# A change to a kernel

A Trainium2 kernel in Tile. Each change is traced through the code before it is run; then its result is given, and at the end why.

## The inputs

From the reference program:

~~~python
D_MODEL = 1024
BATCH = 1
SEQ = 256
DEPTH = 2
CTX_LEN = 256
GRID_W = 64
CONV_DIM = 512
CONV_K = 31
NA_HEADS = 8
HEAD_DIM = 64
NA_DIM = NA_HEADS * HEAD_DIM
NA_KH_MAX = 8
NA_KW = 16
ROPE_THETA = 10000.0
FFN_DIM = 2816
FFN_CONV_K = 3
N_BRANCH = 2
EPS = 1e-6
GLU_END = 2 * CONV_DIM
QKV_END = GLU_END + 3 * NA_DIM
IN_DIM = QKV_END + N_BRANCH * D_MODEL
N_MIXERS = 2
SB_HEADS = 16
SB_HEAD_DIM = D_MODEL // SB_HEADS
Q_BLOCK = 128
D_RNN = (D_MODEL * 5) // 4
LRU_BLOCKS = 10
LRU_BLOCK_W = D_RNN // LRU_BLOCKS
CONV_W = 4
LRU_C = 8.0
D_FF = ((8 * D_MODEL // 3 + 127) // 128) * 128
N_SUB = 3
MACARON_W = 0.5
N_SB_LAYERS = (DEPTH + 1) // 2
N_LRU_LAYERS = DEPTH // 2
_drawn_inputs = setup_inputs
def setup_inputs(seed=0):
    out = dict(first_inputs(seed))
    for name, value in second_inputs(seed + 1).items():
        if name != "x":
            out[name + "_2"] = value
    return out
def setup_inputs(seed=0):
    import zlib
    import numpy as np
    out = dict(_drawn_inputs(seed))
    spreads = {}
    factors = {'norm1_g': 8.0,
     'conv_dw_b': 6.096,
     'conv_ln_g': 8.0,
     'conv_ln_b': 8.0,
     'na_rpb': 8.0,
     'norm2_g': 5.443,
     'ffn_dw_b': 4.849,
     'lru_b_r_2': 7.524,
     'lru_b_i_2': 3.331,
     'final_norm_g_2': 2.803}
    for name, (base, spread) in spreads.items():
        noise = np.random.default_rng([zlib.crc32(name.encode()), seed]).standard_normal(out[name].shape)
        drawn = base * np.exp(spread * noise) if base else spread * noise
        out[name] = jnp.asarray(drawn.astype(out[name].dtype))
    for name, factor in factors.items():
        out[name] = (out[name] * factor).astype(out[name].dtype)
    return out
~~~

## The kernel

This version passes the check below. Parts that the changes do not touch are left out, as marked.

~~~python
import math
from contextlib import ExitStack
import numpy as np
import concourse.bass as bass
import concourse.tile as tile
from concourse import mybir
from concourse._compat import with_exitstack
F32 = mybir.dt.float32
F32R = mybir.dt.float32r
AF = mybir.ActivationFunctionType
ALU = mybir.AluOpType
AX = mybir.AxisListType
P = 128
D = 1024
T = 256
KD = 8
# ... lines 17 to 21 left out
RNN = 1280
KR = 10
EPS = 1e-6
NEG = -1.0e30
N_HALVES = 562
FILL_NS = 15000
# ... lines 28 to 33 stand in the diff
PA0 = 0
PV0 = 200
C_ID, C_ONE, C_R, C_U, C_TRI, C_COS, C_SIN = 0, 128, 256, 384, 512, 640, 896
NC_COLS = 1152
_VEC = [
    ("c", 8), ("c_ctx", 8), ("c_2", 8),
    ("b_ada", 96), ("mod_b", 144),
    ("norm1_g", 16), ("norm2_g", 16), ("final_norm_g", 8),
    ("norm_g_2", 48), ("final_norm_g_2", 8),
# ... lines 43 to 48 left out
for _n, _w in _VEC:
    VO[_n] = _o
    _o += _w
# ... lines 52 to 58 stand in the diff
        self.pos = 0
        self.order = []
        self.raw = {}
# ... lines 62 to 64 left out
        self.n_split = 0
        self.heads = {}
    def load_to(self, i):
        while self.n_load <= min(i, N_HALVES - 1):
            t = self.pr.tile([P, 1024], F32, tag="raw", name="raw")
            self.nc.sync.dma_start(out=t, in_=self.dram[self.n_load])
            self.raw[self.n_load] = t
            self.n_load += 1
    def head_to(self, i):
        while self.n_head <= min(i, N_HALVES - 1):
            self.load_to(self.n_head)
            h = self.ph.tile([P, 1024], F32R, tag="whi", name="whi", bufs=4)
            if self.on_dve and self.n_head % self.on_dve == 0:
                self.nc.vector.tensor_copy(h, self.raw[self.n_head])
            else:
                self.nc.scalar.copy(h, self.raw[self.n_head])
            self.heads[self.n_head] = h
# ... lines 82 to 88 stand in the diff
            self.nc.vector.tensor_tensor(l, r, h.bitcast(F32), op=ALU.subtract)
            self.hl[self.n_split] = (h, l)
            self.n_split += 1
            self.load_to(self.n_split + self.AHEAD_LOAD - 1)
# ... lines 93 to 99 stand in the diff
        self.order.append((key, r0, c0, n))
        self.pos += n
        s = slice(o * P, (o + n) * P)
        return h[:, s], l[:, s]
@with_exitstack
def two_block_kernel(ctx: ExitStack, tc: tile.TileContext, order, xT_d, ctxT_d, wst, mv0, mv, vec_d, cst_d, rpb_d, wri_d, out_d):
    nc = tc.nc
    V, S, PE, G = nc.vector, nc.scalar, nc.tensor, nc.gpsimd
    one = ctx.enter_context(tc.tile_pool(name="one", bufs=1))
    praw = ctx.enter_context(tc.tile_pool(name="praw", bufs=3))
    phl = ctx.enter_context(tc.tile_pool(name="phl", bufs=3))
    pada = ctx.enter_context(tc.tile_pool(name="pada", bufs=4))
# ... lines 112 to 114 left out
    pslot = ctx.enter_context(tc.tile_pool(name="pslot", bufs=1))
    pps = ctx.enter_context(tc.tile_pool(name="pps", bufs=5, space=bass.MemoryType.PSUM))
    cst = one.tile([P, NC_COLS], F32, name="cst")
    vec = one.tile([P, NV_COLS], F32, name="vec")
    xT = one.tile([P, KD, 2 * T], F32, name="xT")
    csil = one.tile([P, 24], F32, name="csil")
    crep = one.tile([P, 2, KD, 2, 16], F32, name="crep")
    mod = one.tile([P, 30 + 12, KD], F32, name="mod")
    eps_c = one.tile([P, 1], F32, name="eps_c")
    am = one.tile([P, 16, KD], F32, name="am")
    ident, ones = cst[:, C_ID:C_ID + P], cst[:, C_ONE:C_ONE + P]
    rmat, umat = cst[:, C_R:C_R + P], cst[:, C_U:C_U + P]
    cos_t, sin_t = cst[:, C_COS:C_COS + T], cst[:, C_SIN:C_SIN + T]
    def vcol(name, i, n=1):
        return vec[:, VO[name] + i:VO[name] + i + n]
    class Slots:
        def __init__(self, first, w, dt=F32):
            self.first, self.w, self.dt, self.t = first, w, dt, {}
# ... lines 133 to 146 left out
    def tmp(w=512, dt=F32):
        return ptmp.tile([P, 512], dt, tag="tmp", name="tmp")[:, :w]
    def psum():
        return pps.tile([P, 512], F32, tag="ps", name="ps")
    def po():
        return pps.tile([P, 512], F32, tag="po", name="po", bufs=1)
    ssq = one.tile([P, 2 * T], F32, name="ssq")
    rstd = one.tile([P, 2 * T], F32, name="rstd")
    h_hi = one.tile([P, KD, 2 * T + 2], F32R, name="h_hi")
    h_lo = one.tile([P, KD, 2 * T], F32R, name="h_lo")
    W = Weights(nc, praw, phl, wst)
# ... lines 158 to 179 left out
    def first_load(c):
        for k in range(KD):
            n = c * KD + k
            if n < 4:
                if n == 0:
                    first_tiles["wide"] = wide()
                t = first_tiles["wide"][:, 512 * n:512 * n + 512]
            elif n < 28:
                t = pslot.tile([P, 512], F32, tag=f"s{n - 4}", name=f"s{n - 4}")
            else:
                if n % 2 == 0:
                    first_tiles["ada"] = pada.tile([P, 1024], F32, tag="ada", name="ada")
                t = first_tiles["ada"][:, 512 * (n % 2):512 * (n % 2) + 512]
            nc.sync.dma_start(out=t, in_=mv0[c, k])
            first_tiles[c, k] = t
    def first_product(c):
        q = pps.tile([P, 512], F32, tag="mv", name="mv", bufs=2)
        for k in range(KD):
            r = 32 * (k % 4)
            PE.matmul(
                q[r:r + 32, :], lhsT=crep[:, 0, k].rearrange("p a b -> p (a b)"),
                rhs=first_tiles.pop((c, k)), start=k < 4, stop=k >= 4,
            )
        rows = pada.tile([P, 512], F32, tag="rows", name="rows", bufs=1)
        S.copy(rows, q)
        return rows
    def first_finish(c, rows):
        q = psum()
        for j in range(4):
            PE.transpose(q[:, j * P:j * P + P], rows[:, j * P:j * P + P], ident)
        cols = slice(2 * c, 2 * c + 2)
        b = vcol("b_ada", 0, 16).rearrange("p (s k) -> p s k", s=2)[:, :, cols]
        for v, slot in ((0, 0), (1, 30)):
            m = mod[:, slot:slot + 2, cols]
            V.tensor_reduce(
                m, q.rearrange("p (s k e x) -> p s k e x", s=2, k=2, e=4)[:, :, :, :, 16 * v], axis=AX.X, op=ALU.add
            )
            V.tensor_tensor(m, m, b, op=ALU.add)
            V.scalar_tensor_tensor(
                am[:, v, cols], m[:, 1], 1.0, vcol("norm1_g", 2 * c, 2), op0=ALU.add, op1=ALU.mult
            )
    def first_norm():
        segs = [(0, T, am[:, 0], mod[:, 0]), (T, 2 * T, am[:, 1], mod[:, 30])]
        for c in range(4):
            tiles = norm_tiles(segs, range(2 * c, 2 * c + 2))
            next(tiles)
            yield
            next(tiles)
            yield
            next(tiles, None)
# ... lines 230 to 235 stand in the diff
            t = pada.tile([P, 1024], F32, tag="ada", name="ada")
            nc.sync.dma_start(out=t, in_=mv[g - 2, k])
            for h in range(2):
                ada_loaded[ada_next[0], h] = t[:, 512 * h:512 * h + 512]
            ada_next[0] += 1
    def matvec(g, cset, jobs):
        q = pps.tile([P, 512], F32, tag="mv", name="mv", bufs=2)
        for k in range(0, KD, 2):
            n = g * KD + k
            ada_load(n + 4)
            for e in range(2):
                for h in range(2):
                    r = 64 * h + 32 * e
                    PE.matmul(
                        q[r:r + 32, :], lhsT=crep[:, cset, k + e].rearrange("p a b -> p (a b)"),
                        rhs=ada_loaded.pop((n + e, h)), start=k == 0, stop=k == KD - 2,
                    )
            ada_load(n + 6)
            yield 900
        while fin:
            finalize()
        rows = pada.tile([P, 512], F32, tag="rows", name="rows", bufs=1)
        S.copy(rows, q)
        fin.append((g, rows, jobs))
    def finalize():
        g, rows, jobs = fin.pop(0)
        q = psum()
        for j in range(4):
            PE.transpose(q[:, j * P:j * P + P], rows[:, j * P:j * P + P], ident)
        qv = q.rearrange("p (j h e x) -> p h e j x", j=4, h=2, e=2)
        for v, slot, bcol in jobs:
            m = mod[:, slot, :].rearrange("p (h j) -> p h j", h=2)
            b = vec[:, bcol:bcol + KD].rearrange("p (h j) -> p h j", h=2)
            V.tensor_tensor(m, qv[:, :, 0, :, 16 * v], b, op=ALU.add)
            V.tensor_tensor(m, qv[:, :, 1, :, 16 * v], m, op=ALU.add)
# ... lines 271 to 282 left out
    def fill(steps):
        while steps > 0 and mvq:
            try:
                if next(mvq[0]):
                    steps -= 1
            except StopIteration:
                mvq.pop(0)
    hooks = []
# ... lines 291 to 293 left out
    def after(n, fn):
        deferred.append((now[0] + n, fn))
# ... lines 296 to 299 left out
    def finish_deferred():
        while deferred:
            now[0] += 1
            run_deferred()
    def tick(pe_ns):
# ... lines 305 to 308 left out
        if hooks:
            try:
                next(hooks[0])
            except StopIteration:
                hooks.pop(0)
        since[0] += pe_ns
        if since[0] > FILL_NS:
            since[0] -= FILL_NS
            fill(1)
    def drain_hooks():
        while hooks:
            tick(0)
    def need(*slots):
        for s in slots:
# ... lines 323 to 340 stand in the diff
        V.tensor_scalar(v, q, -0.5 / width, -0.5 * EPS, op0=ALU.mult, op1=ALU.add)
        V.tensor_tensor(t, y, y, op=ALU.mult)
        V.tensor_tensor(t, t, v, op=ALU.mult)
        V.scalar_tensor_tensor(y, t, 1.5, y, op0=ALU.add, op1=ALU.mult)
    def rstd_of(t0, t1, steps=3):
        n = t1 - t0
        fill(1)
        q = psum()
        PE.matmul(q[:, :n], lhsT=ones, rhs=ssq[:, t0:t1], start=True, stop=False)
# ... lines 350 to 355 stand in the diff
        g = norm_tiles(segs)
        lazy.extend([lambda: next(g, None)] * (KD + 1))
    def norm_tiles(segs, ks=range(KD)):
        rests = []
        def rest(k, t0, t1, hp, s):
            V.scalar_tensor_tensor(
                h_lo[:, k, t0:t1], hp, s, h_hi[:, k, t0:t1].bitcast(F32), op0=ALU.add, op1=ALU.subtract
            )
        for k in ks:
            for t0, t1, a, sh in segs:
                hp = tmp(t1 - t0)
                V.scalar_tensor_tensor(
                    hp, xT[:, k, t0:t1], a[:, k:k + 1], rstd[:, t0:t1], op0=ALU.mult, op1=ALU.mult
                )
                s = sh[:, k:k + 1]
                S.activation(h_hi[:, k, t0:t1], hp, AF.Identity, bias=s)
                if len(rests) == len(segs):
                    rest(*rests.pop(0))
                rests.append((k, t0, t1, hp, s))
            if k < ks[-1]:
                yield
        yield
        for r in rests:
# ... lines 379 to 398 stand in the diff
            PE.matmul(q[:, :T], lhsT=wh, rhs=h_lo[:, k, T:], start=False, stop=False)
            PE.matmul(q[:, :T + 2], lhsT=wl, rhs=h_hi[:, k, T:], start=False, stop=k == KD - 1)
        def late(q, r):
            b = psml.tile([P, 1], F32, tag="eb", name="eb")
            V.tensor_reduce(b, q[:, T:T + 2], axis=AX.X, op=ALU.add)
            V.tensor_tensor(r, q[:, :T], rstd[:, :T], op=ALU.mult)
            return b
        part = cols[:4]
# ... lines 407 to 414 stand in the diff
                mm(q, k, c)
        er = pbig.tile([P, 4, T], F32, tag="pt", name="pt")
        todo = [(c, er[:, i], late(q, er[:, i])) for i, (c, q) in enumerate(zip(part, qs))]
        now[0] += 1
        run_deferred()
        def evacs():
            for t in todo:
                evac(*t)
                yield
        hooks.append(evacs())
        for j, c in enumerate(cols[4:n_early]):
            q = psum()
            for k in range(KD):
                mm(q, k, c)
                if k % LE == 2 and lazy:
                    lazy.pop(0)()
            tick(2600)
            r = tmp(T)
# ... lines 433 to 439 stand in the diff
        return a
    def mm3(q, wb, rh, rl, start, stop):
        wh, wl = wb
        PE.matmul(q, lhsT=wh, rhs=rh, start=start, stop=False)
        PE.matmul(q, lhsT=wh, rhs=rl, start=False, stop=False)
        PE.matmul(q, lhsT=wl, rhs=rh, start=False, stop=stop)
    def proj(key, cols, ks, rhs, n, evac, pump_ns, r0=0, group=1):
        i = 0
        while i < len(cols):
            part = cols[i:i + group]
            i += len(part)
            ns = len(part) * len(ks) * 3 * n * 0.425
            qs = [psum() for _ in part]
            for j, k in enumerate(ks):
                for _ in range(2 if j == 0 else 1):
                    if lazy:
                        lazy.pop(0)()
                for q, c in zip(qs, part):
                    rh, rl = rhs(k)
                    mm3(q[:, :n], W.block(key, r0 + k * P, c), rh, rl, j == 0, j == len(ks) - 1)
                if group > 1 and not lazy:
                    pump(pump_ns * group / len(ks))
            if group == 1:
                pump(pump_ns)
            for c, q in zip(part, qs):
                evac(c, q)
            tick(ns)
            group = 1
    def hrhs(t0, t1):
        return lambda k: (h_hi[:, k, t0:t1], h_lo[:, k, t0:t1])
    def split_out(hi, lo, src):
        S.copy(hi, src)
# ... lines 472 to 478 stand in the diff
        key = ("w_in", l)
        upad = wide()[:, :4 * ns * UW].rearrange("p (i s t) -> p i s t", s=ns, t=UW)
        cacc = Slots(0, n_tok)
        qT, kT, vt = Slots(4, 512), Slots(8, 512), Slots(12, 512)
        a_hi, a_lo = Slots(16, n_tok, F32R), Slots(20, n_tok, F32R)
        c_hi, c_lo = Slots(12, n_tok, F32R), Slots(0, n_tok, F32R)
        m_st, m_lo, m_hi = Slots(4, n_tok), Slots(4 if l == 0 else 8, n_tok, F32R), Slots(16, n_tok, F32R)
        for z in (slice(0, CPAD), slice(CPAD + T, UW)):
# ... lines 487 to 498 stand in the diff
            )
            glu_done[0] += 1
        def conv_task():
            for i in range(0, 4, 2):
                while i + 2 > glu_done[0]:
                    yield 0
                for t in range(CK):
                    for j in (i, i + 1):
                        acc = seg_view(cacc[j], ns)
                        w = vcol("conv_dw", (l * CK + t) * 4 + j)
                        src = upad[:, j, :, t:t + T]
                        if t == 0:
                            S.activation(acc, src, AF.Identity, scale=w, bias=vcol("conv_dw_b", l * 4 + j))
                        else:
                            V.scalar_tensor_tensor(acc, src, w, acc, op0=ALU.mult, op1=ALU.add)
                            yield n_tok * 1.04 + 130
# ... lines 515 to 521 stand in the diff
            PE.matmul(rp[:, :T], lhsT=rmat, rhs=dst, start=True, stop=True)
            t1 = tmp(T)
            V.tensor_tensor(t1, rp[:, :T], sin_t, op=ALU.mult)
            t2 = tmp(T)
            V.tensor_tensor(t2, dst, cos_t, op=ALU.mult)
            V.tensor_tensor(dst, t1, t2, op=ALU.add)
        def q_evac(c, q):
            i = (c - 1024) // P
            S.activation(qT[i][:, :n_tok], q[:, :n_tok], AF.Copy, scale=0.125)
            hooks.append(rope(qT[i][:, :T]))
        def k_evac(c, q):
            i = (c - 1536) // P
# ... lines 534 to 539 stand in the diff
            for k in range(KD):
                wh, wl = W.block(key, k * P, 2048 + 256 * half, 2)
                for c in range(4):
                    tk = slice(P * c, P * c + P)
                    PE.matmul(qs[c][:, :T], lhsT=h_hi[:, k, tk], rhs=wh, start=k == 0, stop=False)
                    PE.matmul(qs[c][:, :T], lhsT=h_lo[:, k, tk], rhs=wh, start=False, stop=False)
                    PE.matmul(qs[c][:, :T], lhsT=h_hi[:, k, tk], rhs=wl, start=False, stop=k == KD - 1)
# ... lines 547 to 549 left out
            for c in range(4):
                S.copy(vt[c][:, 256 * half:256 * half + 256], qs[c][:, :T])
# ... lines 552 to 556 left out
        bias = {}
        def load_bias(n):
            if n < 8:
                tag = ("s18", "s22", "s19", "s23")[n % 4]
                bias[n] = pslot.tile([P, 512], F32, tag=tag, name=tag)
                _, i, qc = units[n]
                nc.sync.dma_start(
                    out=bias[n].rearrange("p (e t) -> p e t", e=2),
                    in_=rpb_d[l, 2 * i:2 * i + 2, qc].rearrange("e p t -> p e t"),
                )
        def scores(u):
            kind, i, qc = u
            tq = T * kind + P * qc
            qs = [po() if u in units[:2] else psum(), psum()]
# ... lines 571 to 592 left out
        def scale(u):
# ... lines 594 to 638 left out
        drain_hooks()
# ... lines 640 to 662 left out
        def conv_norm():
# ... lines 664 to 685 left out
            for i in range(4):
                V.tensor_tensor(cacc[i], cacc[i], rstd[:, :n_tok], op=ALU.mult)
            for i in range(4):
                t = tmp(n_tok)
                S.activation(t, cacc[i], AF.Silu,
                             scale=vcol("conv_ln_g", l * 4 + i), bias=vcol("conv_ln_b", l * 4 + i))
                sil.append(t)
            for i in range(4):
                if i % 2 == 0:
                    yield
                split_out(c_hi[i], c_lo[i], sil[i])
        sil = []
        first, second = Slots(24, n_tok), Slots(20, n_tok)
        gt = [first[j] if l == 1 or j < 4 else second[j - 4] for j in range(8)]
        hooks.append(conv_norm())
        def cv_evac(c, q):
            j = c // P
            t = tmp(n_tok)
            V.tensor_tensor(t, q[:, :n_tok], gt[j], op=ALU.mult)
            t2 = tmp(n_tok)
            V.tensor_tensor(t2, t, m_st[j], op=ALU.add)
            split_out(m_hi[j], m_lo[j], t2)
        proj(key, [2560 + P * j for j in range(8)], range(KD), hrhs(0, n_tok), n_tok, gate_evac, 0)
        drain_hooks()
        finish_deferred()
        proj(("w_conv_out", l), [P * j for j in range(8)], range(4),
             lambda k: (c_hi[k], c_lo[k]), n_tok, cv_evac, 0)
        finish_deferred()
        need(l * 6 + 2)
        if l == 1:
            need(9, 10)
            norm_early(mod[:, 10], mod[:, 9], vcol("norm2_g", 8, 8))
        gates = [(0, T, mod[:, l * 6 + 2])]
        if l == 0:
            gates.append((T, 2 * T, mod[:, 30 + 2]))
# ... lines 721 to 726 stand in the diff
                V.scalar_tensor_tensor(
                    xT[:, j, t0:t1], q[:, t0:t1], g[:, j:j + 1], xT[:, j, t0:t1], op0=ALU.mult, op1=ALU.add
# ... lines 729 to 734 stand in the diff
        n_tok = 2 * T if l == 0 else T
        ns = n_tok // T
        pz = 1500 if l == 0 else 600
        nk = 11 if l == 0 else 22
        ring = []
        def buffer():
            if l == 0:
                return tmp(n_tok)
            if not ring:
                wd = wide()
                ring.extend(wd[:, T * i:T * i + T] for i in range(8))
                more = Slots(22, T)
                ring.extend(more[i] for i in range(4))
            ring.append(ring.pop(0))
# ... lines 749 to 751 left out
        def up_evac(c, q, bias=None):
            nonlocal u_hi, u_lo
            i = c // P
            if bias is not None:
                V.tensor_scalar(q, q, bias, None, op0=ALU.add)
            w = [vcol("ffn_dw", (l * 3 + t) * 44 + i) for t in range(3)]
            t = buffer()
            S.activation(t, q[:, :n_tok], AF.Identity, scale=w[1], bias=vcol("ffn_dw_b", l * 44 + i))
            uh, ul = u_hi, u_lo
            late = 1 if l == 1 else 0
            def taps():
                tv, qv = seg_view(t, ns), seg_view(q[:, :n_tok], ns)
                V.scalar_tensor_tensor(
                    tv[:, :, 1:], qv[:, :, :T - 1], w[0], tv[:, :, 1:], op0=ALU.mult, op1=ALU.add
                )
                V.scalar_tensor_tensor(
                    tv[:, :, :T - 1], qv[:, :, 1:], w[2], tv[:, :, :T - 1], op0=ALU.mult, op1=ALU.add
# ... lines 769 to 776 left out
            a = pend.pop(i - 22)
# ... lines 778 to 785 left out
            def split():
                split_out(uh[(i - 22) % nk], ul[(i - 22) % nk], t)
            after(1 + late, gate)
            after(2 + 2 * late, split)
        if l == 0:
            need(3, 4)
            rstd_of(0, n_tok)
            norm_split([
# ... lines 794 to 814 stand in the diff
                        xT[:, j, t0:t1], q[:, t0:t1], g[:, j:j + 1], xT[:, j, t0:t1], op0=ALU.mult, op1=ALU.add
# ... lines 816 to 828 stand in the diff
    def sub_gate(l, j, half):
        need(12 + 9 * l + 3 * j + 2)
        next_norm(l, j)
        g = am[:, 5]
        if half:
            V.tensor_scalar(g, sub_mod(l, j, 2), 1.0, 0.5, op0=ALU.add, op1=ALU.mult)
        else:
            V.tensor_scalar(g, sub_mod(l, j, 2), 1.0, None, op0=ALU.add)
        return [(0, T, g)]
    def swiglu(l, j, f):
        u_hi, u_lo = Slots(0, T, F32R), Slots(11, T, F32R)
        pend = {}
        def up_evac(c, q, bias=None):
            i = c // P
            if i < 22:
                t = tmp(T)
                S.activation(t, q[:, :T], AF.Silu, bias=0.0 if bias is None else bias)
                pend[i] = t
                return
            u = pend.pop(i - 22)
            if bias is None:
                V.tensor_tensor(u, q[:, :T], u, op=ALU.mult)
            else:
# ... lines 852 to 858 stand in the diff
             T, res, 2500)
    def stick_breaking(l, j):
        qT, kT = Slots(0, T), Slots(4, T)
        vt = Slots(8, 256)
        o_hi, o_lo = Slots(12, T, F32R), Slots(16, T, F32R)
        key = ("sb_w_qkv_2", 0)
        def q_evac(c, q, bias):
# ... lines 866 to 872 stand in the diff
        wd = wide()
        big = [pbig.tile([P, 4, T], F32, tag="pt", name="pt") for _ in range(2)]
        sps = [wd[:, 768 * e:768 * e + 768] for e in range(2)]
        sps.append(big[0][:, :3].rearrange("p a t -> p (a t)"))
        neg = wd[:, 1536:1536 + T]
        zt = [xT[:, 3 * e:3 * e + 3, T:] for e in range(2)] + [big[1][:, :3]]
        V.tensor_scalar(neg[:, :P], cst[:, C_TRI:C_TRI + P], -NEG, NEG, op0=ALU.mult, op1=ALU.add)
# ... lines 880 to 882 left out
        def stage_a(i):
            qs = [psum() for _ in range(2)]
            for q, hp in zip(qs, halves):
                PE.matmul(q[:, :T], lhsT=kT[i][hp, :P], rhs=qT[i][hp], start=True, stop=True)
            for q, hp in zip(qs, halves):
                PE.matmul(q[:, T:T + P], lhsT=kT[i][hp, P:], rhs=qT[i][hp, P:], start=True, stop=True)
            z = zt[i % 3]
            for e, q in enumerate(qs):
                V.tensor_tensor(z[:, e], q[:, :T], neg, op=ALU.add)
                V.tensor_tensor(z[:, 2, P * e:P * e + P], q[:, T:T + P], neg[:, :P], op=ALU.add)
            sp = sps[i % 3].rearrange("p (a t) -> p a t", t=T)
            S.activation(sp, z, AF.Abs)
            S.activation(sp, sp, AF.Exp, scale=-1.0)
            S.activation(sp, sp, AF.Ln, bias=1.0)
        def stage_m(i):
            sp = sps[i % 3].rearrange("p (a t) -> p a t", t=T)
            V.scalar_tensor_tensor(sp, zt[i % 3], 0.0, sp, op0=ALU.max, op1=ALU.add)
        def heads(ap):
            return ap.rearrange("p (e t) -> p e t", e=2)
        def stage_b(i):
            sp, z = sps[i % 3], zt[i % 3]
            qa, qb = psum(), psum()
            PE.matmul(qa, lhsT=umat, rhs=sp[:, :512], start=True, stop=True)
            PE.matmul(heads(qa)[:, :, P:], lhsT=ones, rhs=sp[:, 512:], start=False, stop=True, skip_group_check=True)
# ... lines 907 to 913 left out
        def stage_c(i):
# ... lines 915 to 917 left out
            for e in range(2):
                PE.matmul(o[halves[e], :T], lhsT=vt[i // 2][:, cs[e]], rhs=da[:, T * e:T * e + T], start=True, stop=True)
            for e in range(2):
                PE.matmul(o[halves[e], P:T], lhsT=vt[4 + i // 2][:, cs[e]], rhs=db[:, P * e:P * e + P],
                          start=False, stop=True, skip_group_check=True)
            split_out(o_hi[i], o_lo[i], o[:, :T])
        def v_part(part):
            qs = [psum() for _ in range(2)]
            for k in range(KD):
                wh, wl = W.block(key, k * P, 2048 + 256 * part, 2)
                for c in range(2):
                    tk = slice(P * c, P * c + P)
                    PE.matmul(qs[c][:, :T], lhsT=h_hi[:, k, tk], rhs=wh, start=k == 0, stop=False)
                    PE.matmul(qs[c][:, :T], lhsT=h_lo[:, k, tk], rhs=wh, start=False, stop=False)
                    PE.matmul(qs[c][:, :T], lhsT=h_hi[:, k, tk], rhs=wl, start=False, stop=k == KD - 1)
# ... lines 933 to 948 left out
                stage_a(n + 3)
            tick(3700)
        finish_deferred()
# ... lines 952 to 961 stand in the diff
        V.tensor_scalar(t2, e, 2.0, None, op0=ALU.add)
        V.reciprocal(t2, t2)
        V.tensor_tensor(e, e, t2, op=ALU.mult)
        V.tensor_tensor(t2, e, e, op=ALU.mult)
        V.memset(a, 1.0 / 19)
# ... lines 967 to 980 stand in the diff
        for n in range(4):
            nc.sync.dma_start(out=wri[n], in_=wri_d[:, 512 * n:512 * n + 512])
        nc.sync.dma_start(out=wd[:, :512], in_=wri_d[:, 2048:])
# ... lines 984 to 988 left out
        key = ("lru_w_in_2", 0)
        for i in range(6):
            V.memset(hxs[i][:, :3], 0.0)
        def xb_evac(c, q, bias=0.0):
            i = (c - RNN) // P
            hx = hxs[i % 6]
            S.activation(hx[:, 3:3 + T], q[:, :T], AF.Identity, bias=bias)
            x = xc[i]
            S.activation(x, hx[:, 0:T], AF.Identity, scale=vcol("lru_conv_w", i), bias=vcol("lru_conv_b", i))
            def taps():
                for tap in range(1, 4):
                    V.scalar_tensor_tensor(
                        x, hx[:, tap:tap + T], vcol("lru_conv_w", tap * KR + i), x, op0=ALU.mult, op1=ALU.add
# ... lines 1002 to 1004 left out
        def gates_of(i):
            q = psum()
            PE.matmul(q[:, :T], lhsT=wri_block(i), rhs=xc[i], start=True, stop=True)
            PE.matmul(q[:, T:], lhsT=wri_block(KR + i), rhs=xc[i], start=True, stop=True)
# ... lines 1009 to 1015 stand in the diff
            S.activation(xc[i], rg[i], AF.Exp, scale=s8[:, i:i + 1])
            S.activation(rg[i], rg[i], AF.Tanh, scale=p8[:, i:i + 1])
            t = tmp(T)
            G.tensor_tensor(t, xc[i], xc[i], op=ALU.mult)
            after(1, lambda: V.scalar_tensor_tensor(rg[i], t, 1.0, rg[i], op0=ALU.add, op1=ALU.mult))
        def scan(i):
            V.tensor_tensor(ig[i], ig[i], rg[i], op=ALU.mult)
            V.tensor_tensor_scan(ig[i], xc[i], ig[i], initial=0.0, op0=ALU.mult, op1=ALU.add)
        def output(i, src):
            t = tmp(T)
            S.activation(t, src, AF.Gelu_apprx_tanh)
            y = tmp(T)
# ... lines 1028 to 1031 left out
        def gate_evac(c, q):
# ... lines 1033 to 1038 left out
            elif i < 7:
# ... lines 1040 to 1042 left out
            elif i == 7:
                for n in range(4):
                    output(n, gt[n])
            elif i == 8:
# ... lines 1047 to 1051 left out
        W.on_dve = 2
        proj(key, [P * i for i in range(KR)], range(KD), hrhs(0, T), T, gate_evac, 0)
        W.on_dve = 0
        res = residual(sub_gate(l, j, False))
        finish_deferred()
        proj(("lru_w_out_2", 0), [P * i for i in range(KD)], range(KR), lambda k: (y_hi[k], y_lo[k]),
# ... lines 1058 to 1106 stand in the diff
            swiglu(l, 2, 1)
        rstd_of(0, T)
        for k in range(KD):
            o = tmp(T)
            V.scalar_tensor_tensor(
                o, xT[:, k, :T], vcol("final_norm_g_2", k), rstd[:, :T], op0=ALU.mult, op1=ALU.mult
            )
            nc.sync.dma_start(out=out_d[k], in_=o)
        assert W.pos == 8 * N_HALVES, W.pos
def _constants():
# ... lines 1117 to 1120 left out
    first = (i % 32) < 16
    for p in range(P):
        if first[p]:
# ... lines 1124 to 1144 left out
def kernel(**inputs):
# ... lines 1146 to 1158 left out
    vec = np.concatenate([src[n].reshape(w, P).T for n, w in _VEC], axis=1)
# ... lines 1160 to 1171 left out
    args = [nc.dram_tensor(f"in_{n}", s, F32, kind="ExternalInput").ap() for n, s in shapes.items()]
    args.append(nc.dram_tensor("out_0", (KD, P, T), F32, kind="ExternalOutput").ap())
# ... lines 1174 to 1184 left out
    for key, r0, c0, n in order[0].order:
        if key not in mats:
            mats[key] = mat(key)
        half, o = divmod(pos, 8)
# ... lines 1189 to 1195 left out
~~~

## The check

Each version is built for the chip and then run in the instruction-level simulator with its race detector on. The run must end, and the outputs must be finite and agree with the reference within bounds. A version can fail by a data race, a semaphore race, a deadlock, NaN or inf, wrong values, a read of memory that it has not written, or a refusal by the build. The simulator fills memory that was never written with NaN and refuses most reads of bytes that still belong to an earlier tile. Tile gives a tile its slot at its first write; tiles of one tag take their slots in the order in which the code first writes them, while other ready work may be reordered; a deadlock over slots is found when the kernel is built.

## Change 1, to the kernel above

~~~diff
--- before.py
+++ after.py
@@ -28,6 +28,7 @@
 LZ = 4
 LE = 4
 NE1 = 4
+NEG1 = 4
 PZ1 = 1000
 PV1 = 450
 PA1 = 0
@@ -52,7 +53,8 @@
 NV_COLS = _o
 class Weights:
     AHEAD_LOAD = 2
-    AHEAD_SPLIT = 2
+    ahead_split = 1
+    ahead_head = 0
     on_dve = 0
     def __init__(self, nc, pool_raw, pool_hl, dram):
         self.nc, self.pr, self.ph, self.dram = nc, pool_raw, pool_hl, dram
@@ -82,7 +84,7 @@
             self.n_head += 1
     def split_to(self, i):
         while self.n_split <= min(i, N_HALVES - 1):
-            self.head_to(self.n_split + 1)
+            self.head_to(self.n_split + self.ahead_head)
             r = self.raw.pop(self.n_split)
             h = self.heads.pop(self.n_split)
             l = self.ph.tile([P, 1024], F32R, tag="wlo", name="wlo")
@@ -93,7 +95,7 @@
     def block(self, key, r0, c0, n=1):
         half, o = divmod(self.pos, 8)
         assert o + n <= 8
-        self.split_to(half + self.AHEAD_SPLIT)
+        self.split_to(half + self.ahead_split)
         if o == 0:
             self.hl.pop(half - 1, None)
         h, l = self.hl[half]
@@ -230,6 +232,7 @@
             if c < 3:
                 first_finish(c + 1, first_product(c + 1))
         ada_load(2 * KD + 4)
+        W.ahead_split, W.ahead_head = 2, 1
     def ada_load(n):
         while ada_next[0] < min(n, 30 * KD):
             g, k = divmod(ada_next[0], KD)
@@ -323,18 +326,18 @@
             finish(mv_tasks[s])
             while any(f[0] <= s for f in fin):
                 finalize()
-    ss_last = [None]
-    def ss_add(k, t0, t1):
-        x = xT[:, k, t0:t1]
+    ss_last = {}
+    def ss_add(k, t0, t1, o=0, g=1.0):
+        x, acc = xT[:, k, t0:t1], ssq[:, t0 + o:t1 + o]
         if k == 0:
-            S.activation(ssq[:, t0:t1], x, AF.Square)
-        elif k == KD - 1:
-            ss_last[0] = tmp(t1 - t0)
-            S.activation(ss_last[0], x, AF.Square)
+            S.activation(acc, x, AF.Square, scale=g)
+            return
+        q = tmp(t1 - t0)
+        S.activation(q, x, AF.Square, scale=g)
+        if k == KD - 1:
+            ss_last[o] = q
         else:
-            q = tmp(t1 - t0)
-            S.activation(q, x, AF.Square)
-            V.tensor_tensor(ssq[:, t0:t1], ssq[:, t0:t1], q, op=ALU.add)
+            V.tensor_tensor(acc, acc, q, op=ALU.add)
     def rsqrt(y, q, n, width):
         S.activation(y, q, AF.Abs_reciprocal_sqrt, scale=1.0 / width, bias=eps_c)
         v, t = tmp(n), tmp(n)
@@ -350,6 +353,18 @@
         PE.matmul(q[:, :n], lhsT=ones, rhs=ss_last[0], start=False, stop=True)
         fill(steps - 1)
         rsqrt(rstd[:, t0:t1], q[:, :n], n, D)
+    def rstd_of_two():
+        fill(1)
+        q = psum()
+        both, first, t = rstd[:, :T], rstd[:, T:], tmp(T)
+        for o in (0, T):
+            PE.matmul(q[:, o:o + T], lhsT=ones, rhs=ssq[:, o:o + T], start=True, stop=False)
+            PE.matmul(q[:, o:o + T], lhsT=ones, rhs=ss_last[o], start=False, stop=True)
+        rsqrt(first, q[:, :T], T, D)
+        V.tensor_tensor(t, first, first, op=ALU.mult)
+        V.tensor_tensor(t, t, q[:, T:], op=ALU.mult)
+        rsqrt(both, t, T, D)
+        V.tensor_tensor(both, both, first, op=ALU.mult)
     lazy = []
     def norm_split(segs):
         assert not lazy
@@ -379,20 +394,22 @@
             rest(*r)
     early = []
     n_early = [0]
-    def norm_early(sc, sh, g):
+    def norm_early(sc, sh, g, g_before=None):
         slot = 4 + 2 * (n_early[0] % 2)
         n_early[0] += 1
         a = scaled(slot, sc, g)
+        if g_before is not None:
+            V.tensor_tensor(a, a, g_before, op=ALU.mult)
         hi, lo = h_hi[:, :, 2 * T], h_hi[:, :, 2 * T + 1]
         S.copy(hi, sh)
         V.tensor_tensor(lo, sh, hi.bitcast(F32), op=ALU.subtract)
-        early.append((a, sh))
+        early.append((a, sh, g_before))
     def early_tile(k):
         a = early[0][0][:, k:k + 1]
         hi = h_hi[:, k, T:2 * T]
         S.activation(hi, xT[:, k, :T], AF.Copy, scale=a)
         V.scalar_tensor_tensor(h_lo[:, k, T:2 * T], xT[:, k, :T], a, hi.bitcast(F32), op0=ALU.mult, op1=ALU.subtract)
-    def proj_early(key, cols, n, evac, pump_ns, n_early=8):
+    def proj_early(key, cols, evac, pump_ns, n_early=8, t1=T):
         def mm(q, k, c):
             wh, wl = W.block(key, k * P, c)
             PE.matmul(q[:, :T + 2], lhsT=wh, rhs=h_hi[:, k, T:], start=k == 0, stop=False)
@@ -407,8 +424,12 @@
         qs = [psum() for _ in part]
         for k in range(KD):
             if k == 2:
-                rstd_of(0, T, 0)
-                norm_split([(0, T) + early.pop()])
+                a, sh, g_before = early.pop()
+                if g_before is None:
+                    rstd_of(0, t1, 0)
+                else:
+                    rstd_of_two()
+                norm_split([(0, T, a, sh)])
             if k >= LZ and lazy:
                 lazy.pop(0)()
             for q, c in zip(qs, part):
@@ -433,7 +454,16 @@
             evac(c, r, late(q, r))
         while lazy:
             lazy.pop(0)()
+        if g_before is not None:
+            hooks.append(scale_x(g_before))
+        if t1 > T:
+            hooks.append(norm_tiles([(T, t1, scaled(1, mod[:, 37], vcol("norm1_g", 8, 8)), mod[:, 36])]))
         proj(key, cols[n_early:], range(KD), hrhs(0, T), T, evac, pump_ns)
+    def scale_x(g):
+        for k in range(KD):
+            x = xT[:, k, :T]
+            V.scalar_tensor_tensor(x, x, g[:, k:k + 1], rstd[:, T:], op0=ALU.mult, op1=ALU.mult)
+            yield
     def scaled(slot, sc, g):
         a = am[:, slot]
         V.scalar_tensor_tensor(a, sc, 1.0, g, op0=ALU.add, op1=ALU.mult)
@@ -472,7 +502,7 @@
         after(1, lambda: V.tensor_tensor(lo, src, hi.bitcast(F32), op=ALU.subtract))
     def seg_view(ap, ns):
         return ap.rearrange("p (s t) -> p s t", s=ns)
-    def mixer1(l, first_group):
+    def mixer1(l):
         n_tok = 2 * T if l == 0 else T
         ns = n_tok // T
         pz = 2500 if l == 0 else PZ1
@@ -487,12 +517,14 @@
             V.memset(upad[:, :, :, z], 0.0)
         pend = {}
         glu_done = [0]
-        def glu_evac(c, q):
+        def glu_evac(c, q, bias=None):
             if c < 512:
+                if bias is not None:
+                    V.tensor_scalar(q, q, bias, None, op0=ALU.add)
                 pend[c] = q
                 return
             sg = tmp(n_tok)
-            S.activation(sg, q[:, :n_tok], AF.Sigmoid)
+            S.activation(sg, q[:, :n_tok], AF.Sigmoid, bias=0.0 if bias is None else bias)
             i = (c - 512) // P
             V.tensor_tensor(
                 upad[:, i, :, CPAD:CPAD + T], seg_view(pend.pop(c - 512)[:, :n_tok], ns), seg_view(sg, ns), op=ALU.mult
@@ -515,7 +547,10 @@
         cols = [c for i in range(4) for c in (P * i, 512 + P * i)]
         conv = conv_task()
         bg.insert(0, conv)
-        proj(key, cols, range(KD), hrhs(0, n_tok), n_tok, glu_evac, pz, group=4 if first_group else 1)
+        if l == 0:
+            proj(key, cols, range(KD), hrhs(0, n_tok), n_tok, glu_evac, pz, group=4)
+        else:
+            proj_early(key, cols, glu_evac, pz, NEG1, 2 * T)
         def rope(dst):
             yield
             rp = psum()
@@ -534,6 +569,8 @@
             S.copy(kT[i], q)
             hooks.append(rope(kT[i][:, :T]))
         proj(key, [1024 + P * i for i in range(4)], range(KD), hrhs(0, n_tok), n_tok, q_evac, pz)
+        if l == 1:
+            drain_hooks()
         proj(key, [1536 + P * i for i in range(4)], range(KD), hrhs(0, 2 * T), 2 * T, k_evac, 2500)
         def v_half(half):
             qs = [psum() for _ in range(4)]
@@ -721,6 +758,7 @@
         proj(("w_out", l), [P * j for j in range(KD)], range(KD), lambda k: (m_hi[k], m_lo[k]),
              n_tok, residual(gates), pz / 2, group=4)
     def residual(gates):
+        S.preload_act_table_set("abs_reciprocal_sqrt_and_small")
         def evac(c, q):
             j = c // P
             for t0, t1, g in gates:
@@ -729,6 +767,8 @@
                 )
             ss_add(j, gates[0][0], gates[-1][1])
             if early:
+                if early[0][2] is not None:
+                    ss_add(j, 0, T, T, early[0][2][:, j:j + 1])
                 early_tile(j)
         return evac
     def conv_ffn(l):
@@ -794,21 +834,20 @@
                 (0, T, scaled(2, mod[:, 4], vcol("norm2_g", 0, 8)), mod[:, 3]),
                 (T, 2 * T, scaled(3, mod[:, 34], vcol("norm2_g", 0, 8)), mod[:, 33]),
             ])
+        if l == 0:
+            hooks.append(lambda_rates())
         need(l * 6 + 5)
         gates = [(0, T, mod[:, l * 6 + 5])]
         if l == 0:
             gates.append((T, 2 * T, mod[:, 35]))
-        res = residual(gates)
         for hf in range(22 // nk):
             u_hi, u_lo = Slots(0, n_tok, F32R), Slots(11, n_tok, F32R)
             cols = [c for i in range(nk * hf, nk * hf + nk) for c in (P * i, P * (22 + i))]
             if l == 1:
-                proj_early(("w_up", l), cols, n_tok, up_evac, pz, NE1)
+                proj_early(("w_up", l), cols, up_evac, pz, NE1)
             else:
                 proj(("w_up", l), cols, range(KD), hrhs(0, n_tok), n_tok, up_evac, pz, group=4 if hf == 0 else 1)
             def down_evac(c, q):
-                if hf == 22 // nk - 1:
-                    return res(c, q)
                 j = c // P
                 for t0, t1, g in gates:
                     V.scalar_tensor_tensor(
@@ -816,13 +855,20 @@
                     )
             drain_hooks()
             finish_deferred()
+            if hf == 22 // nk - 1:
+                if l == 0:
+                    need(6, 7)
+                    norm_early(mod[:, 7], mod[:, 6], vcol("norm1_g", 8, 8))
+                else:
+                    sub_norm(0, 0, vcol("final_norm_g", 0, 8))
+                down_evac = residual(gates)
             proj(("w_down", l), [P * j for j in range(KD)], range(nk), lambda k: (u_hi[k], u_lo[k]),
                  n_tok, down_evac, pz, r0=nk * hf * P)
     def sub_mod(l, j, what):
         return mod[:, 12 + 9 * l + 3 * j + what]
-    def sub_norm(l, j):
+    def sub_norm(l, j, g_before=None):
         need(12 + 9 * l + 3 * j, 12 + 9 * l + 3 * j + 1)
-        norm_early(sub_mod(l, j, 1), sub_mod(l, j, 0), vcol("norm_g_2", (l * 3 + j) * 8, 8))
+        norm_early(sub_mod(l, j, 1), sub_mod(l, j, 0), vcol("norm_g_2", (l * 3 + j) * 8, 8), g_before)
     def next_norm(l, j):
         if (l, j) != (1, 2):
             sub_norm(l + (j == 2), (j + 1) % 3)
@@ -852,7 +898,7 @@
                 V.scalar_tensor_tensor(u, q[:, :T], bias, u, op0=ALU.add, op1=ALU.mult)
             after(1, lambda: split_out(u_hi[i - 22], u_lo[i - 22], u))
         cols = [c for i in range(22) for c in (P * i, P * (22 + i))]
-        proj_early(("ffn_w_gu_2", l, f), cols, T, up_evac, 700)
+        proj_early(("ffn_w_gu_2", l, f), cols, up_evac, 700)
         res = residual(sub_gate(l, j, True))
         finish_deferred()
         proj(("ffn_w_down_2", l, f), [P * i for i in range(KD)], range(22), lambda k: (u_hi[k], u_lo[k]),
@@ -866,7 +912,7 @@
             V.tensor_scalar(qT[c // P], q, bias, 0.125, op0=ALU.add, op1=ALU.mult)
         def k_evac(c, q):
             S.copy(kT[(c - D) // P], q[:, :T])
-        proj_early(key, [P * i for i in range(KD)], T, q_evac, 900)
+        proj_early(key, [P * i for i in range(KD)], q_evac, 900)
         proj(key, [D + P * i for i in range(KD)], range(KD), hrhs(0, T), T, k_evac, 900)
         S.preload_act_table_set("natural_log_exp_and_others")
         ws = {}
@@ -952,10 +998,12 @@
         res = residual(sub_gate(l, j, False))
         proj(("sb_w_o_2", 0), [P * i for i in range(KD)], range(KD), lambda k: (o_hi[k], o_lo[k]),
              T, res, 900, group=4)
+    rates = []
     def lambda_rates():
         lam = vcol("lru_lambda", 0, KR)
         sc = [psml.tile([P, KR], F32, tag=f"lam{i}", name=f"lam{i}", bufs=1) for i in range(5)]
         e, t, t2, a, s8 = sc
+        rates.extend((s8, a))
         V.tensor_scalar(t, lam, -1.0, None, op0=ALU.mult)
         V.tensor_tensor(t2, lam, t, op=ALU.min)
         S.activation(e, t2, AF.Exp)
@@ -967,14 +1015,14 @@
         for c in (17, 15, 13, 11, 9, 7, 5, 3, 1):
             V.tensor_tensor(a, a, t2, op=ALU.mult)
             V.tensor_scalar(a, a, 1.0 / c, None, op0=ALU.add)
+            yield
         V.tensor_tensor(a, a, e, op=ALU.mult)
         V.tensor_scalar(a, a, 2.0, None, op0=ALU.mult)
         V.scalar_tensor_tensor(a, t, 0.0, a, op0=ALU.max, op1=ALU.add)
         V.tensor_scalar(s8, a, -8.0, None, op0=ALU.mult)
         V.tensor_scalar(a, a, 8.0, None, op0=ALU.mult)
-        p8 = a
-        return s8, p8
     def rglru(l, j):
+        s8, p8 = rates
         xc, rg, ig, gt = Slots(0, T), Slots(5, T), Slots(10, T), Slots(15, T)
         wd = wide()
         wri = Slots(20, 512)
@@ -1009,7 +1057,7 @@
             S.activation(rg[i], q[:, :T], AF.Sigmoid, bias=vcol("lru_b_r", i))
             S.activation(ig[i], q[:, T:], AF.Sigmoid, bias=vcol("lru_b_i", i))
             G.tensor_tensor(ig[i], ig[i], xc[i], op=ALU.mult)
-        proj_early(key, [RNN + P * i for i in range(KR)], T, xb_evac, 600)
+        proj_early(key, [RNN + P * i for i in range(KR)], xb_evac, 600)
         drain_hooks()
         finish_deferred()
         def decay(i):
@@ -1058,49 +1106,32 @@
              T, res, 900, group=4)
     with tc.manual_schedule():
         nc.sync.dma_start(out=vec[:, :24], in_=vec_d[:, :24])
+        for i in range(0, KD, 2):
+            for t0, x_d in ((0, xT_d), (T, ctxT_d)):
+                nc.sync.dma_start(out=xT[:, i:i + 2, t0:t0 + T], in_=x_d[:, i:i + 2])
+        nc.sync.dma_start(out=cst, in_=cst_d)
         first_load(0)
-        nc.scalar.dma_start(out=xT[:, :, :T], in_=xT_d)
-        nc.scalar.dma_start(out=xT[:, :, T:], in_=ctxT_d)
-        nc.scalar.dma_start(out=cst, in_=cst_d)
-        nc.scalar.dma_start(out=vec[:, 24:], in_=vec_d[:, 24:])
+        nc.sync.dma_start(out=vec[:, 24:], in_=vec_d[:, 24:])
+        W.load_to(1)
+        for c in range(1, 4):
+            first_load(c)
+            if c == 1:
+                W.load_to(2)
         V.memset(eps_c, EPS)
         S.activation(csil, vec[:, :24], AF.Silu)
         for i, o in ((0, 0), (1, 8)):
             V.tensor_copy(crep[:, 0, :, i, :], csil[:, o:o + KD].unsqueeze(2).to_broadcast([P, KD, 16]))
             V.tensor_copy(crep[:, 1, :, i, :], csil[:, 16:24].unsqueeze(2).to_broadcast([P, KD, 16]))
-        W.load_to(0)
-        first_load(1)
-        W.load_to(1)
-        first_load(2)
-        W.load_to(2)
-        first_load(3)
         for k in range(KD):
             ss_add(k, 0, 2 * T)
-        rows = first_product(0)
         rstd_of(0, 2 * T)
-        first_finish(0, rows)
-        s8, p8 = lambda_rates()
+        first_finish(0, first_product(0))
         mvq.extend(mv_tasks[s] for s in range(2, 30))
+        g = first_norm()
+        lazy.extend([lambda: next(g, None)] * (KD + 1))
         for l in range(2):
-            if l == 0:
-                g = first_norm()
-                lazy.extend([lambda: next(g, None)] * (KD + 1))
-            else:
-                need(6, 7)
-                n1 = vcol("norm1_g", 8, 8)
-                rstd_of(0, 2 * T)
-                norm_split([(0, T, scaled(0, mod[:, 7], n1), mod[:, 6])])
-                hooks.append(norm_tiles([(T, 2 * T, scaled(1, mod[:, 37], n1), mod[:, 36])]))
-            mixer1(l, True)
+            mixer1(l)
             conv_ffn(l)
-        rstd_of(0, T)
-        sub_norm(0, 0)
-        for k in range(KD):
-            V.scalar_tensor_tensor(
-                xT[:, k, :T], xT[:, k, :T], vcol("final_norm_g", k), rstd[:, :T], op0=ALU.mult, op1=ALU.mult
-            )
-            ss_add(k, 0, T)
-            early_tile(k)
         for l in range(2):
             swiglu(l, 0, 0)
             (stick_breaking if l == 0 else rglru)(l, 1)
~~~

### Trace

1. Hunks in order.
 - `NEG1 = 4`: constant for the early gated columns.
 - `Weights`: `ahead_split` starts at 1 and `ahead_head` at 0 (tags `raw`, `whi`, `wlo`); `first_norm` raises them to 2 and 1.
 - `ss_add`: `ss_last` becomes a dict, with an offset `o` and a scale `g`, on `ssq` and the `tmp` tag.
 - `rstd_of_two`: one `ps` bank, `rstd[:, :T]`, `rstd[:, T:]`.
 - `norm_early` / `proj_early`: `g_before`, `t1`, two new hooks (`scale_x`, context `norm_tiles`).
 - `mixer1`: `glu_evac` gains `bias`; layer 1 goes through `proj_early(key, cols, glu_evac, pz, NEG1, 2 * T)`; `drain_hooks()` before the k projection.
 - `residual`: table preload, second square sum. `conv_ffn`: `lambda_rates` as a hook, `norm_early` or `sub_norm` before the last down projection.
 - `lambda_rates` becomes a generator filling `rates`; `rglru` reads it.
 - Startup DMAs reordered onto `nc.sync`; the main loop shortened.

2. Weight look-ahead. For half 0, `split_to(1)` calls `head_to(0)` then `head_to(1)`; `heads.pop(0)` and `heads.pop(1)` both find their entries. With (2, 1), `split_to(half + 2)` with `head_to(n_split + 1)` is the old arrangement. `load_to` is monotone, so the early `W.load_to(2)` repeats nothing. This closes for the names; DMA order differs only in issue.

3. `ss_last[0]` in `rstd_of`. Is the key 0 always set before the read? `ss_add(k, 0, 2 * T)` has default `o=0`, and k = 7 stores `ss_last[0]`, 512 wide. In layer 0's `residual`, gates run 0..2T, so the stored tile is 512 wide again and `rstd_of(0, t1, 0)` with `t1 = 512` matches. It closes by `ss_last[o] = q`.

4. `rstd_of_two`. Two groups sit in one bank: columns 0..255 start and stop, then 256..511 start. The Trainium skill (PSUM) says a starting matmul clears bits over the whole 2 KiB bank, not data. The first group has had its second matmul by then, so nothing further accumulates there. Arithmetic: `first` = r1; t = r1²·Σ(xg)²; `both` = rsqrt(t/D + eps)·r1, which multiplies x·g·a with `a` already times `g_before`. That equals the second norm of the scaled x. `scale_x` reads `rstd[:, T:]` = r1, after `while lazy: lazy.pop(0)()` has emitted all tiles from unscaled x. It closes.

5. `lambda_rates` as a hook. It is appended in `conv_ffn(0)`; `drain_hooks()` in that function finishes it, so `s8` and `a` are complete long before `rglru` does `s8, p8 = rates`. The tags have `bufs=1` and are unique. It closes.

6. Early tiles in layer 0's down projection. `early_tile` writes `h_hi[:, k, T:2T]`, last read by the second half's up projection, which is issued earlier; Tile orders the reuse. Column slots `am` 4 and 6 alternate. It closes.

7. `mixer1(1)`, the reordered evacuations. `cols` is [0, 512, 128, 640, 256, 768, 384, 896]. `proj_early` takes `part = cols[:4]` and puts their evacuations into a generator: `hooks.append(evacs())`, one `evac` per `next`. `for j, c in enumerate(cols[4:n_early])` with `n_early = 4` is empty, so no `tick` falls there. Then `proj(key, cols[n_early:], ...)` runs the remaining four with group 1: matmuls, `pump(pump_ns)`, `evac(c, q)`, `tick(ns)`. The printed part of `tick` advances `hooks[0]` once. Question: does `conv_task` still find its inputs written?

8. The test is `while i + 2 > glu_done[0]: yield 0`, and `glu_done[0] += 1` counts completions without naming which channel block completed. By hand, with `hooks` empty on entry (layer 0 drained them, and its down projection adds none):
 - column 256: pump, `glu_done` = 0, conv yields 0; evac stores `pend[256]`; tick runs early evac 0, which stores `pend[0]`.
 - column 768: pump, count 0; evac writes `upad[:, 2]`, count 1; tick runs early evac 512, which writes `upad[:, 0]`, count 2.
 - column 384: pump, 0 + 2 > 2 is false, so conv enters with i = 0.

9. In conv at i = 0, t = 0, the loop is `for j in (i, i + 1)`. There is no yield at t = 0, as `yield n_tok * 1.04 + 130` is in the else branch. It issues `S.activation(acc, src, AF.Identity, ...)` with `src = upad[:, 0, :, t:t + T]`, then the same with `upad[:, 1, ...]`. The writer of `upad[:, 1]` is `glu_evac(640)`: tick after 384 runs early evac 128, tick after 896 runs early evac 640. So the writer is emitted after the read.

10. Who wrote those bytes under this tile? `upad` is a fresh `wide()` tile for layer 1. The memsets `V.memset(upad[:, :, :, z], 0.0)` write only the pads, `slice(0, CPAD)` and `slice(CPAD + T, UW)`. The interior of block 1 has no writer in layer 1 before the read; what lies there is left from an earlier tile. Tile can order the later write behind the read, but it cannot supply a write that the code has not yet issued. This is a read ahead of its first write in program order.

11. Can a hidden line save it? `pump` and the head of `tick` are left out. `pump` must survive zero yields: in the old grouped layer 1, lazy emptied at the eighth k and `pump` ran with count 0. Conv was inserted with `bg.insert(0, conv)`, so it is first in line, and the allowance is `PZ1 = 1000` against a step of 256·1.04 + 130 = 396. If the pump of column 384 somehow skipped conv, the one of column 896 meets count 2 again, with block 1 still unwritten. Were older hooks pending, evac 640 would be later still. Nothing printed makes evacuations of the first four precede those of 256 and 768.

12. Layer 0 is unaffected: `proj(... group=4)` evacuates 0, 512, 128, 640 directly in order, so the count 2 there means blocks 0 and 1.

13. Remaining places. `glu_evac` with bias: `tensor_scalar(q, q, bias, ...)` on SBUF fp32 with a [P, 1] operand and `bias=bias` in the Sigmoid activation are legal. The context `norm_tiles` hook sits behind evacs, and the new `drain_hooks()` before the k projection completes it before `hrhs` of width 2T is read. In startup, `cst` and `vec` are written by DMAs issued before the readers. No second fault shows.

14. Weighing: the one fault follows from counting ticks and comes in layer 1's first convolution, on every schedule, since program order itself is wrong. The forecast is that the first complaint is the activation reading `upad[:, 1]` interior bytes that this tile has not written and that belong to an earlier tile. A plain wrong value is the lesser alternative, should the check not see the bytes as foreign.

Verdict before the run: it reads memory that it has not written, or goes out of bounds (chance of passing: 8 in 100).

### Result

The version read memory that it had not written, or went out of bounds.

~~~text
RuntimeError: Attempt to read data for sbuf tensor wide_6194 (id: 939) accessed memory that's potentially conflicting with
  - wide_2513 (line 148, id: 425)
~~~

## Trying a fix

Steps 7 to 11 found this fault. The tensor read, `wide_6194` (id 939), matches layer 1's `upad`; `wide_2513` (line 148, id 425) is the earlier holder of block 1's unwritten interior. Readiness must name channel blocks, because `evacs` no longer keeps the order that a count assumes.

~~~diff
--- before.py
+++ after.py
@@ -517,5 +517,5 @@
             V.memset(upad[:, :, :, z], 0.0)
         pend = {}
-        glu_done = [0]
+        glu_done = set()
         def glu_evac(c, q, bias=None):
             if c < 512:
@@ -530,8 +530,8 @@
                 upad[:, i, :, CPAD:CPAD + T], seg_view(pend.pop(c - 512)[:, :n_tok], ns), seg_view(sg, ns), op=ALU.mult
             )
-            glu_done[0] += 1
+            glu_done.add(i)
         def conv_task():
             for i in range(0, 4, 2):
-                while i + 2 > glu_done[0]:
+                while not {i, i + 1} <= glu_done:
                     yield 0
                 for t in range(CK):
~~~

Blocks 0 and 1 must both be in the set before the first tap is issued, so `upad[:, 1]` is written by `glu_evac(640)` first. With empty hooks that happens in the tick after column 896; the convolution then starts in the q projection. No tile is added. The risks are a left-out use of `glu_done` as a list, and a slot or ordering fault further on that this stop hid. Layer 0 keeps its order. Chance of passing: 82 in 100.

The patched version passed the check.

The run confirms that waiting for both named blocks removes this read and that the simulator's check finds nothing else; the patched version was not run on a chip. The patch cures the fault and keeps the deferred evacuations. It gives up the convolution's overlap with the last pumps of layer 1's gated columns. That it then starts in the q projection rests on the left-out `pump`. No other printed gate counts completions.

## Why change 1 failed

The rule that decides the case comes from the code: a count stands for particular blocks only while the order of completion guarantees that those blocks are among the ones counted. Before the change, layer 1's projection with `group=4` evacuated directly in the order of `cols`, as layer 0's still does, and so kept the count true. A chip would be harmed too: the program places the read before the write, so stale bytes would enter the convolution (not run).

The trace in hindsight. The forecast was right. Step 8 decided it with the count of 2 made of blocks 2 and 0; step 9 found block 1's writer emitted later, and step 10 that only the pads had been written. Recounted: 256·1.04 + 130 = 396.24, against `PZ1 = 1000`; nine lazy entries do empty at the eighth k. Steps 8 and 11 rest on the left-out `pump` and the head of `tick`; the result fits the assumption that `pump` resumes `conv_task`. Step 14's two candidates, foreign bytes or plain wrong values, are settled by the message in favour of the first. The trace named no second fault, and the patched version's pass agrees for the simulator with its reading of steps 2 to 6 and 13.

To carry over. When a change defers some producers' evacuations and runs others at once, list the new completion order and check every gate that counts completions: the count must still imply the particular blocks its consumer reads.
